# A change to a kernel

A Trainium2 kernel in Tile for eight cores. Each change is traced through the code before it is run; then its result is given, and at the end why.

## The inputs

From the reference program:

~~~python
D_MODEL = 1024
BATCH = 1
SEQ = 512
DEPTH = 1
MIX_W = 1024
CONV_K = 3
CONV_GROUPS = 8
N_HEADS = 16
HEAD_DIM = 64
N_KV = 4
HPG = N_HEADS // N_KV
KV_W = N_KV * HEAD_DIM
L_CMP = 32
STRIDE_CMP = 16
CMP_HIDDEN = 128
L_SEL = 64
N_SEL_BLOCKS = 16
WINDOW = 512
Q_BLOCK = 16
CHUNK = 128
GM_GROUPS = 8
GM_GW = MIX_W // GM_GROUPS
N_BRANCH = 3
EPS = 1e-6
NEG = -1e30
A_OFF = 0
A_COLS = 4 * MIX_W
B_OFF = A_OFF + A_COLS
B_COLS = 2 * MIX_W + 6 * KV_W + 3 * N_HEADS
C_OFF = B_OFF + B_COLS
C_COLS = 3 * MIX_W
G_OFF = C_OFF + C_COLS
G_COLS = N_BRANCH * D_MODEL
IN_COLS = G_OFF + G_COLS
kernel_name = "hybrid_conv_nsa_gmlp_gated_block"
_first_inputs = setup_float32
_narrow_inputs = setup_float32
~~~

The reference program's inputs, by name, type and shape, before any split over the cores:

~~~text
x: bfloat16 [1, 512, 1024]
c: bfloat16 [1, 1024]
g_pre: bfloat16 [1, 1024]
g_post: bfloat16 [1, 1024]
w_ada: bfloat16 [1, 1024, 3072]
b_ada: bfloat16 [1, 3072]
w_in: bfloat16 [1, 1024, 13872]
conv_w: bfloat16 [1, 3, 1024]
conv_b: bfloat16 [1, 1024]
pos_ck: bfloat16 [1, 32, 64]
w_ck1: bfloat16 [1, 2048, 128]
w_ck2: bfloat16 [1, 128, 64]
pos_cv: bfloat16 [1, 32, 64]
w_cv1: bfloat16 [1, 2048, 128]
w_cv2: bfloat16 [1, 128, 64]
ln_g: bfloat16 [1, 1024]
ln_b: bfloat16 [1, 1024]
w_s: bfloat16 [1, 8, 128, 128]
b_s: bfloat16 [1, 8, 128]
w_br: bfloat16 [1, 3, 1024, 1024]
w_out: bfloat16 [1, 1024, 1024]
~~~

## The kernel

This version passes the check below. Lines that stand in the diff are not repeated here, as marked.

~~~python
import numpy as np
from contextlib import ExitStack
from concourse import mybir
import concourse.bass as bass
AF = mybir.ActivationFunctionType
ALU = mybir.AluOpType
AX = mybir.AxisListType
BF = mybir.dt.bfloat16
F32 = mybir.dt.float32
ET = mybir.EngineType
G8 = [list(range(8))]
BIG = 1e30
EPS = 1e-6
def input_shard_spec():
    r8 = ("core_a", "core_b", "hbm")
    return {
        "c": (None, r8),
        "w_ada": (None, r8, None),
        "w_ck1": (None, None, "hbm"),
        "w_cv1": (None, None, "hbm"),
        "conv_w": (None, None, r8),
        "conv_b": (None, r8),
        "ln_g": (None, r8),
        "ln_b": (None, r8),
        "w_s": (None, r8, None, None),
        "b_s": (None, r8, None),
        "w_br": (None, None, None, r8),
    }
def kernel(tc, ins, outs):
    nc = tc.nc
    slopes = np.zeros((8, 128, 2), np.float32)
    for r in range(8):
        for h in range(2):
            slopes[r, :, h] = -(np.float32(2.0) ** np.float32(-8.0 * (2 * r + h + 1) / 16))
    slopes_d = nc.inline_tensor(slopes.reshape(8 * 128, 2), name="alibi_slopes")
    with ExitStack() as es:
        body(tc, nc, es, ins, outs, slopes_d)
def body(tc, nc, es, ins, outs, slopes_d):
    PE, V, S, G, SP = nc.tensor, nc.vector, nc.scalar, nc.gpsimd, nc.sync
    P = es.enter_context(tc.sbuf_pool(name="const", bufs=1))
    T = es.enter_context(tc.sbuf_pool(name="tmp", bufs=2))
    PP = es.enter_context(tc.psum_pool(name="pp", bufs=3))
    PS = es.enter_context(tc.psum_pool(name="psc", bufs=2))
    PT = es.enter_context(tc.psum_pool(name="ptr", bufs=2))
    PO = es.enter_context(tc.psum_pool(name="po", bufs=1))
    es.enter_context(tc.manual_schedule(engines={ET.PE, ET.Activation, ET.DVE, ET.SP}))
    def bank():
        return PP.tile([128, 512], F32, name="proj", tag="proj")
    def sb(shape, dtype, name):
        return P.tile(shape, dtype, name=name)
    wi = ins["w_in"][0].rearrange("(k p) c -> p k c", p=128)
    x2 = sb([64, 1024], BF, "x2")
    cT = sb([128, 1], BF, "cT")
    rows = sb([40, 128], BF, "rows")
    chr_ = sb([6, 128], BF, "chr_")
    slp = sb([128, 2], F32, "slp")
    wada = sb([128, 3072], BF, "wada")
    SP.dma_start(out=wada[:, 0:2048], in_=ins["w_ada"][0, :, 0:2048])
    SP.dma_start(out=cT[:], in_=ins["c"][0].rearrange("(p o) -> p o", o=1))
    apid = S.partition_id()
    S.dma_start(out=x2[:], in_=ins["x"][0, bass.ds(apid * 64, 64), :])
    vpid = V.partition_id()
    dum = sb([128, 2], F32, "dum")
    V.memset(dum[:], 0.0)
    S.activation(dum[:, 1:2], dum[:, 0:1], AF.Gelu_apprx_tanh)
    SP.dma_start(out=rows[0:24, :], in_=ins["b_ada"][0].rearrange("(j p) -> j p", p=128))
    SP.dma_start(out=rows[24:32, :], in_=ins["g_pre"][0].rearrange("(j p) -> j p", p=128))
    SP.dma_start(out=rows[32:40, :], in_=ins["g_post"][0].rearrange("(j p) -> j p", p=128))
    pid = SP.partition_id()
    g = pid // 2
    def wpart(t, c0, cols, off, dyn):
        return SP.dma_start(out=t[:, :, c0:c0 + cols], in_=wi[:, :, bass.ds(dyn + off, cols)])
    def wblock(off, name):
# ... lines 74 to 82 stand in the diff
    G.memset(ones[:], 1.0)
    ident = sb([128, 128], BF, "ident")
    G.affine_select(out=ident[:], in_=ones[:], pattern=[[-1, 128]], base=0, channel_multiplier=1, compare_op=ALU.is_equal, fill=0.0)
    mhalf = sb([128, 4], F32, "mhalf")
    G.memset(mhalf[:], -0.5)
    dmm = sb([128, 512], BF, "dmm")
    V.memset(dmm[:], 0.0)
    ss = sb([64, 2], F32, "ss")
    sqj = sb([64, 1024], BF, "sqj")
    ct2 = sb([128, 1], F32, "ct2")
    S.activation(ct2[:], cT[:], AF.Tanh, scale=0.5)
    sc_ = sb([128, 1], F32, "sc_")
    V.scalar_tensor_tensor(out=sc_[:], in0=ct2[:], scalar=1.0, in1=cT[:], op0=ALU.add, op1=ALU.mult)
    sc = sb([128, 1], BF, "sc")
    V.tensor_scalar_mul(sc[:], sc_[:], 0.5)
    S.activation(sqj[:, 0:512], x2[:, 0:512], AF.Square, accum_out=ss[:, 0:1])
    V.tensor_tensor_reduce(out=sqj[:, 512:1024], in0=x2[:, 512:1024], in1=x2[:, 512:1024], scale=1.0, scalar=1024 * EPS, op0=ALU.mult, op1=ALU.add, accum_out=ss[:, 1:2])
    pada = bank()
    for j in range(16):
        PE.matmul(pada[:, j:j + 1], wada[:, j * 128:(j + 1) * 128], sc[:], start=True, stop=True)
    adap = sb([128, 16], F32, "adap")
    rs = sb([64, 1], F32, "rs")
    V.tensor_scalar(out=rs[:], in0=ss[:, 0:1], scalar1=ss[:, 1:2], scalar2=1.0 / 1024, op0=ALU.add, op1=ALU.mult)
    adac = S.copy(adap[:], pada[:, 0:16])
    powi = G.tensor_tensor(out=rs[:], in0=rs[:], in1=mhalf[0:64, 0:1], op=ALU.pow)
    adag = sb([128, 8, 16], F32, "adag")
    prow = PT.tile([128, 1024], BF, name="prow", tag="tr")
    PE.transpose(prow[:, 0:40], rows[:], ident[0:40, 0:40])
    vecs = sb([128, 40], F32, "vecs")
    V.tensor_copy(vecs[:], prow[:, 0:40])
    def warm(n):
        for i in range(n):
            dps = PP.tile([128, 512], F32, name="dps", tag="proj")
            PE.matmul(dps[:], dmm[:, 0:128], dmm[:], start=True, stop=True)
    warm(2)
    dh = sb([64, 64], BF, "dh")
    dl = sb([64, 64], BF, "dl")
    V.tensor_scalar_mul(dh[:], ident[0:64, 0:64], rs[:])
    V.scalar_tensor_tensor(out=dl[:], in0=ident[0:64, 0:64], scalar=rs[:], in1=dh[:], op0=ALU.mult, op1=ALU.subtract)
    pxt = [PT.tile([128, 512], F32, name="pxt", tag="tr") for i in range(2)]
    for k in range(8):
        for j, d_ in enumerate((dh, dl)):
            PE.matmul(pxt[k // 4][:, (k % 4) * 64:(k % 4) * 64 + 64], x2[:, k * 128:(k + 1) * 128], d_[:], start=(j == 0), stop=(j == 1))
    ada = sb([128, 24], F32, "ada")
    Am = sb([128, 8], F32, "Am")
    hs = [sb([128, 4, 64], BF, "hs%d" % i) for i in range(2)]
    xg = [sb([128, 4, 8, 64], BF, "xg%d" % i) for i in range(2)]
    with tc.collective(replica_groups=G8, shared_outs=[adag[:], xg[0][:], xg[1][:]], sems=3) as cc:
        trig = []
        i1 = cc.remote_dma_broadcast_einops(adag[:], adap[:], remote_sem=cc.sems[0], repeat="R p f -> S p R f")
        cc.wait_inc(cc.sems[0], i1, acquire=[adag[:]])
        V.tensor_reduce(out=ada[:, 0:16], in_=adag[:].rearrange("p r j -> p j r"), axis=AX.X, op=ALU.add)
        V.tensor_tensor(out=ada[:, 0:16], in0=ada[:, 0:16], in1=vecs[:, 0:16], op=ALU.add)
        V.scalar_tensor_tensor(out=Am[:], in0=ada[:, 8:16], scalar=1.0, in1=vecs[:, 24:32], op0=ALU.add, op1=ALU.mult)
        for i in range(2):
            for k in range(4):
                src = pxt[i][:, k * 64:k * 64 + 64]
                kk = 4 * i + k
                if i:
                    S.activation(hs[i][:, k, :], src, AF.Identity, scale=Am[:, kk:kk + 1], bias=ada[:, kk:kk + 1])
                else:
                    V.tensor_scalar(out=hs[i][:, k, :], in0=src, scalar1=Am[:, kk:kk + 1], scalar2=ada[:, kk:kk + 1], op0=ALU.mult, op1=ALU.add)
            i2 = cc.remote_dma_broadcast_einops(xg[i][:], hs[i][:], remote_sem=cc.sems[1 + i], repeat="R p k t -> S p k R t")
            trig.append(cc.last_trigger)
# ... lines 147 to 176 stand in the diff
    wsn = sb([128, 128], BF, "wsn")
    SP.dma_start(out=wsn[:], in_=ins["w_s"][0, 0])
# ... lines 179 to 202 stand in the diff
    distc = sb([128, 4, 32], F32, "distc")
    rowm = sb([128, 1], F32, "rowm")
    with tc.issue_after(trig[1].ins):
        G.iota(dist[:], pattern=[[1, 512]], base=-384, channel_multiplier=-1, allow_small_or_imprecise_dtypes=True)
        G.iota(distc[:], pattern=[[128, 4], [-16, 32]], base=-31, channel_multiplier=1, allow_small_or_imprecise_dtypes=True)
        G.memset(rowm[:], 1.0)
        G.affine_select(out=rowm[:], in_=rowm[:], pattern=[[0, 1]], base=-31, channel_multiplier=1, compare_op=ALU.is_ge, fill=0.0)
        swp = sb([128, 128], BF, "swp")
        G.tensor_copy(swp[:, 0:64], ident[:, 64:128])
        G.tensor_copy(swp[:, 64:128], ident[:, 0:64])
        for h in range(2):
            G.tensor_scalar(out=Tc[:, h], in0=distc[:], scalar1=slp[:, h:h + 1], scalar2=-1.0, op0=ALU.mult, op1=ALU.mult)
            G.affine_select(out=Tc[:, h], in_=Tc[:, h], pattern=[[128, 4], [-16, 32]], base=-31, channel_multiplier=1, compare_op=ALU.is_ge, fill=BIG)
        for h in range(2):
            G.tensor_scalar(out=Tb[:, h, :], in0=dist[:], scalar1=slp[:, h:h + 1], scalar2=None, op0=ALU.mult)
            G.affine_select(out=Tb[:, h, :], in_=Tb[:, h, :], pattern=[[-1, 512]], base=384, channel_multiplier=1, compare_op=ALU.is_ge, fill=BIG)
        G.memset(Tc[:, :, :, 31:32], BIG)
        onesb = sb([128, 128], BF, "onesb")
        G.memset(onesb[:], 1.0)
    def mmT(ps, w, ks=range(8)):
        for n in ks:
            PE.matmul(ps[:], w[:, n, :], hTk[n], start=(n == 0), stop=(n == 7))
    def projT(w):
# ... lines 226 to 231 stand in the diff
    ps = projT(wkk)
    S.copy(ka[:], ps[:])
    ps = projT(wq)
    pk2 = bank()
    PE.matmul(pk2[:], swp[:], ka[:], start=True, stop=True)
    S.mul(qT[:], ps[:], -0.125)
    V.tensor_copy(kb_[:], pk2[:])
    kx = {1: (ka, kb_), 2: (kb_, ka)}
    vnat = sb([128, 4, 128], BF, "vnat")
    gth = sb([128, 4, 6], F32, "gth")
    gco = sb([128, 4, 6], F32, "gco")
    for tt in range(4):
        ps = bank()
        for k in range(8):
            PE.matmul(ps[:, 0:134], hTk[k][:, tt * 128:(tt + 1) * 128], wn[:, k, :], start=(k == 0), stop=(k == 7))
        V.tensor_copy(vnat[:, tt, :], ps[:, 0:128])
        S.activation(gth[:, tt, :], ps[:, 128:134], AF.Tanh, scale=0.5)
    V.tensor_scalar(out=gco[:], in0=gth[:], scalar1=1.0, scalar2=0.25, op0=ALU.add, op1=ALU.mult)
# ... lines 250 to 319 stand in the diff
    sCv = sC[:].rearrange("p h q j -> p (h q) j")
    mC = sb([128, 8], F32, "mC")
    pCf = sb([128, 8, 32], F32, "pCf")
    lc = sb([128, 2, 4], F32, "lc")
# ... lines 324 to 333 stand in the diff
        for rp in range(4):
# ... lines 335 to 350 stand in the diff
        V.tensor_tensor(out=sCv, in0=sCv, in1=mC[:].unsqueeze(2).to_broadcast([128, 8, 32]), op=ALU.subtract)
    def cmp_exp():
        S.activation(pCf[:].rearrange("p a j -> p (a j)"), sCv.rearrange("p a j -> p (a j)"), AF.Exp, scale=-1.0)
    def cmp_weights():
        V.tensor_reduce(out=lcv, in_=pCf[:], axis=AX.X, op=ALU.add)
        V.reciprocal(lcv, lcv)
# ... lines 357 to 393 stand in the diff
            (r,) = cc.sems
            inc = cc.remote_dma_broadcast_einops(dst[:], src, remote_sem=r, repeat="R p f -> S p R f")
            cc.wait_inc(r, inc, acquire=[dst[:]])
            lasttrig.append(cc.last_trigger)
        return dst
    yg = {}
    lasttrig = []
    def post_b(ps):
        V.tensor_tensor(out=yAT[:], in0=ps[:], in1=cv[:], op=ALU.mult)
        yg[0] = allgather(yAT[:], "yAg", "a")
    def post_g(i):
# ... lines 405 to 411 stand in the diff
    gv_ = gco[:].rearrange("p q (h b) -> p q h b", b=3)
    po = PO.tile([128, 512], F32, name="po", tag="po")
    yBT = sb([128, 512], BF, "yBT")
    U = {}
    def scores(u):
        qt, b = units[u]
        L = (qt + 1) * 128
        sp = []
        for h in range(2):
            rr = slice(64 * h, 64 * h + 64)
            s_ = PS.tile([128, 512], F32, name="s_", tag="sc")
            PE.matmul(s_[:, 0:L], qT[rr, qt * 128:(qt + 1) * 128], kx[b][h][rr, 0:L], start=True, stop=True)
            sp.append(s_)
        st = [T.tile([128, 512], F32, name="st%d" % h) for h in range(2)]
        mn = T.tile([128, 2], F32, name="mn", bufs=3)
        for h in range(2):
            V.tensor_tensor_reduce(out=st[h][:, 0:L], in0=sp[h][:, 0:L], in1=Tb[:, h, 512 - L:512], scale=1.0, scalar=3.0e38,
                                   op0=ALU.add, op1=ALU.min, accum_out=mn[:, h:h + 1])
        U[u] = dict(st=st, mn=mn)
    def exps(u):
        qt, b = units[u]
        L = (qt + 1) * 128
        pe = [T.tile([128, 512], BF, name="pe%d" % h) for h in range(2)]
        for h in range(2):
            S.activation(pe[h][:, 0:L], U[u]["st"][h][:, 0:L], AF.Exp, scale=-1.0, bias=U[u]["mn"][:, h:h + 1], accum_out=lsum[:, qt, h * 3 + b:h * 3 + b + 1])
        U[u]["pe"] = pe
    def coefs(u):
        qt, b = units[u]
        cf = T.tile([128, 2], F32, name="cf", bufs=3)
        V.reciprocal(cf[:], lv[:, qt, :, b])
# ... lines 442 to 448 stand in the diff
        L = (qt + 1) * 128
        pts = [T.tile([128, 512], BF, name="pts%d" % h) for h in range(2)]
        for h in range(2):
            ptp = PT.tile([128, 512], F32, name="ptp", tag="tr")
            for kb in range(qt + 1):
                PE.matmul(ptp[:, kb * 128:(kb + 1) * 128], U[u]["pe"][h][:, kb * 128:(kb + 1) * 128], U[u]["dg"][:, h, :], start=True, stop=True)
            if h == 1 and qt >= 2:
                V.tensor_copy(pts[h][:, 0:L], ptp[:, 0:L])
            else:
                S.copy(pts[h][:, 0:L], ptp[:, 0:L])
        U[u]["pts"] = pts
    def pvs(u):
        qt, b = units[u]
        qs = slice(qt * 128, (qt + 1) * 128)
        for kb in range(qt + 1):
            for h in range(2):
                PE.matmul(po[64 * h:64 * h + 64, qs], vnat[:, kb, (b - 1) * 64:b * 64], U[u]["pts"][h][:, kb * 128:(kb + 1) * 128],
                          start=(b == 1 and kb == 0), stop=False, skip_group_check=True)
    wmT = sb([128, 128], BF, "wmT")
    mv = sb([128, 4, 2], F32, "mv")
    rsd = sb([128, 4], F32, "rsd")
    vn = sb([128, 4, 128], BF, "vn")
    Rb = sb([128, 128], F32, "Rb")
    yCT = sb([128, 512], BF, "yCT")
    spt = sb([128, 4, 128], F32, "spt")
    def c_prep():
        pws = PT.tile([128, 1024], BF, name="pws", tag="tr")
        PE.transpose(pws[:, 0:128], wsn[:], ident[:])
        S.copy(wmT[:], pws[:, 0:128])
        G.affine_select(out=wmT[:], in_=wmT[:], pattern=[[1, 128]], base=0, channel_multiplier=-1, compare_op=ALU.is_ge, fill=0.0)
    def c_norm():
        bc = sb([128, 4, 8, 6], F32, "bc")
        G.tensor_copy(bc[:], bsg[:].rearrange("p r (t s) -> p t r s", t=4))
        for tt in range(4):
            V.bn_aggr(mv[:, tt, :], bc[:, tt].rearrange("p r s -> p (r s)"))
        V.tensor_scalar(out=rsd[:], in0=mv[:, :, 1], scalar1=EPS, scalar2=None, op0=ALU.add)
        G.tensor_tensor(out=rsd[:], in0=rsd[:], in1=mhalf[:], op=ALU.pow)
    def c_vn():
        for tt in range(4):
            V.tensor_scalar(out=vn[:, tt, :], in0=gv[:, tt, :], scalar1=mv[:, tt, 0:1], scalar2=rsd[:, tt:tt + 1], op0=ALU.subtract, op1=ALU.mult)
    def c_spatial():
        prs = bank()
        PE.matmul(prs[:, 0:128], onesb[:], wmT[:], start=True, stop=True)
        psp = bank()
        for tt in range(4):
            PE.matmul(psp[:, tt * 128:(tt + 1) * 128], vn[:, tt, :], wmT[:], start=True, stop=True)
        V.scalar_tensor_tensor(out=Rb[:], in0=prs[:, 0:128], scalar=chf[:, 5:6], in1=bsb[:], op0=ALU.mult, op1=ALU.add)
        V.tensor_scalar_mul(Rb[:], Rb[:], 0.5)
        V.scalar_tensor_tensor(out=spt[:], in0=psp[:].rearrange("p (a f) -> p a f", a=4), scalar=chh[:, 4:5], in1=Rb[:].unsqueeze(1).to_broadcast([128, 4, 128]), op0=ALU.mult, op1=ALU.add)
        V.tensor_tensor(out=yCT[:], in0=spt[:].rearrange("p a f -> p (a f)"), in1=gu[:], op=ALU.mult)
        yg[2] = allgather(yCT[:], "yCg", "c")
    ggb = sb([128, 256], F32, "ggb")
    gg = sb([128, 8], F32, "gg")
    gh = sb([128, 8], BF, "gh")
    gl_ = sb([128, 8], BF, "gl_")
    gd = [sb([128, 8, 128], BF, "gd%d" % i) for i in range(2)]
    self4 = sb([128, 128], F32, "self4")
    with tc.issue_after(trig[1].ins):
        for q in range(4):
            G.tensor_tensor(out=self4[:, 32 * q:32 * q + 32], in0=ident[:, 0:32], in1=ident[:, 32:64], op=ALU.add)
            for j in (2, 3):
                G.tensor_tensor(out=self4[:, 32 * q:32 * q + 32], in0=self4[:, 32 * q:32 * q + 32], in1=ident[:, 32 * j:32 * j + 32], op=ALU.add)
    adap2 = sb([128, 8], F32, "adap2")
    adag2 = sb([128, 8, 8], F32, "adag2")
    def gate_sums():
        pa = bank()
        for j in range(8):
            PE.matmul(pa[:, j:j + 1], wada[:, 2048 + j * 128:2048 + (j + 1) * 128], sc[:], start=True, stop=True)
        S.copy(adap2[:], pa[:, 0:8])
        with tc.collective(replica_groups=G8, shared_outs=[adag2[:]], sems=1, stream="g") as cc:
            (r,) = cc.sems
            inc = cc.remote_dma_broadcast_einops(adag2[:], adap2[:], remote_sem=r, repeat="R p f -> S p R f")
            cc.wait_inc(r, inc, acquire=[adag2[:]])
    def gate_vec():
        V.tensor_reduce(out=gg[:], in_=adag2[:].rearrange("p r j -> p j r"), axis=AX.X, op=ALU.add)
        V.tensor_tensor(out=gg[:], in0=gg[:], in1=vecs[:, 16:24], op=ALU.add)
        V.tensor_tensor(out=gg[:], in0=gg[:], in1=vecs[:, 32:40], op=ALU.mult)
        G.tensor_copy(gh[:], gg[:])
        G.tensor_tensor(out=gl_[:], in0=gg[:], in1=gh[:], op=ALU.subtract)
        for i, v_ in enumerate((gh, gl_)):
            G.tensor_tensor(out=gd[i][:], in0=ident[:].unsqueeze(1).to_broadcast([128, 8, 128]), in1=v_[:].unsqueeze(2).to_broadcast([128, 8, 128]), op=ALU.mult)
    def gate_rows():
        pg = bank()
        for i in range(2):
            for q in range(4):
                PE.matmul(pg[32 * q:32 * q + 32, 0:256], onesb[:, 0:32], gd[i][:, 2 * q:2 * q + 2, :].rearrange("p a j -> p (a j)"),
                          start=(i == 0), stop=(i == 1), tile_position=(0, 32 * q), skip_group_check=True)
        S.copy(ggb[:], pg[:, 0:256])
    def seq(*fs):
        def f():
# ... lines 539 to 548 stand in the diff
        for j, i in ((0, 0), (1, 2)):
            for k in range(8):
                PE.matmul(ps[:, 256 * j:256 * j + 256], wbr[i][:, k, :], yg[i][:, k, 256 * h:256 * h + 256], start=(k == 0), stop=(k == 7))
        tm = sb([128, 512], F32, "tmac%d" % h)
        V.scalar_tensor_tensor(out=tm[:], in0=gtl[:, h, 0:2, :].rearrange("p a t -> p (a t)"), scalar=1.0, in1=ps[:], op0=ALU.add, op1=ALU.mult)
# ... lines 554 to 593 stand in the diff
        for k in range(8):
            PE.matmul(ps[:, 0:256], wbr[1][:, k, :], yg["b%d" % h][:, k, :], start=(k == 0), stop=(k == 7))
        tb = sb([128, 256], F32, "tb%d" % h)
        V.scalar_tensor_tensor(out=tb[:], in0=gtl[:, h, 2, :], scalar=1.0, in1=ps[:, 0:256], op0=ALU.add, op1=ALU.mult)
        mb = sb([128, 256], BF, "mb%d" % h)
        V.tensor_tensor(out=mb[:], in0=mg[h][:], in1=tb[:], op=ALU.add)
        mT[h] = sb([128, 8, 32], BF, "mT%d" % h)
        with tc.collective(replica_groups=G8, shared_outs=[mT[h][:]], sems=1, stream="m%d" % h) as cc:
            (r,) = cc.sems
            inc = cc.remote_dma_broadcast_einops(mT[h][:], mb[:].rearrange("p (s t) -> p s t", s=8), remote_sem=r, rearrange="R p S f -> S p R f")
            cc.wait_inc(r, inc, acquire=[mT[h][:]])
    fb = {}
    def outproj(h):
        pout = bank()
        for k in range(8):
            for q in range(4):
                PE.matmul(pout[32 * q:32 * q + 32, 0:256], mT[h][:, k, :], wo[:, k, 256 * q:256 * q + 256], start=(k == 0), stop=(k == 7),
                          tile_position=(0, 32 * q), skip_group_check=True)
        s2 = sb([128, 1], F32, "s2%d" % h)
        sqo = sb([128, 256], BF, "sqo%d" % h)
        S.activation(sqo[:], pout[:, 0:256], AF.Square, scale=0.5, accum_out=s2[:])
        ps2 = PS.tile([128, 512], F32, name="ps2", tag="sc")
        PE.matmul(ps2[:, 0:1], self4[:], s2[:], start=True, stop=True)
        r2 = sb([128, 1], F32, "r2%d" % h)
        V.tensor_scalar(out=r2[:], in0=ps2[:, 0:1], scalar1=1.0 / 1024, scalar2=EPS, op0=ALU.mult, op1=ALU.add)
        G.tensor_tensor(out=r2[:], in0=r2[:], in1=mhalf[:, 0:1], op=ALU.pow)
        pg2 = sb([128, 256], F32, "pg2%d" % h)
        V.scalar_tensor_tensor(out=pg2[:], in0=pout[:, 0:256], scalar=0.5, in1=ggb[:], op0=ALU.mult, op1=ALU.mult)
        fob = sb([128, 256], BF, "fob%d" % h)
        V.scalar_tensor_tensor(out=fob[:], in0=pg2[:], scalar=r2[:], in1=xr[h][:], op0=ALU.mult, op1=ALU.add)
        fg = sb([128, 8, 256], BF, "fg%d" % h)
        with tc.collective(replica_groups=G8, shared_outs=[fg[:]], sems=1, stream="f%d" % h) as cc:
            (r,) = cc.sems
            inc = cc.remote_dma_broadcast_einops(fg[:], fob[:], remote_sem=r, repeat="R p f -> S p R f")
            cc.wait_inc(r, inc, acquire=[fg[:]])
        fb[h] = fg
    def store(h):
        o = outs[0][0].rearrange("(h r t) c -> h t r c", h=2, t=32)[h]
        for q, e in ((0, SP), (1, S), (2, SP), (3, S)):
            e.dma_start(out=o[:, :, 256 * q:256 * q + 256], in_=fb[h][32 * q:32 * q + 32, :, :])
    branch_b(1)
    branch_ac(0)
    branch_b(0)
    outproj(1)
    outproj(0)
    store(1)
    store(0)
~~~

## The check

Each version is built for the chip and then run in the instruction-level simulator with its race detector on. The run must end, and the outputs must be finite and agree with the reference within bounds. A version can fail by a data race, a semaphore race, a deadlock, NaN or inf, wrong values, a read of memory that it has not written, or a refusal by the build. The simulator fills memory that was never written with NaN and refuses most reads of bytes that still belong to an earlier tile. Tile gives a tile its slot at its first write; tiles of one tag take their slots in the order in which the code first writes them, while other ready work may be reordered; a deadlock over slots is found when the kernel is built. The race detector takes semaphore waits and drains, with what follows from them, as order. Queue order serves between TensorE's matmuls and transposes, except in the row-tile case below; on another engine it does not order a compute instruction's write after an earlier compute instruction's read, whatever the distance. It also counts as data races, when nothing orders them, two engines on one PSUM bank and 32-partition quadrant, reads included; two matmuls from different row tiles of one tiling mode into one bank and quadrant; and two Pool instructions in which different Q7 cores both read or both write the same 16 partitions, the cores being counted from each operand's start partition. A wait on an engine's compute instruction covers its earlier compute instructions. Most reads of SBUF or PSUM bytes last written under another tensor's name are refused, padding included.

## Change 1, to the kernel above

~~~diff
--- before.py
+++ after.py
@@ -74,9 +74,7 @@
         t = sb([128, 8, 128], BF, name)
         wpart(t, 0, 128, off, pid * 128)
         return t
-    wkk = sb([128, 8, 128], BF, "wkk")
-    wpart(wkk, 0, 64, 5632, g * 64)
-    wpart(wkk, 64, 64, 6144, g * 64)
+    wCu = wblock(7728, "wCu")
     def after(d, dep, why):
         tc.add_manual_dep(d.ins, dep.ins.name, mybir.DependencyInfo(mybir.DependencyClass.Sync, mybir.DependencyReason.DATA), reason=why)
     ones = sb([128, 128], F32, "ones")
@@ -147,30 +145,33 @@
             cc.wait_inc(cc.sems[1 + i], i2, acquire=[xg[i][:]])
     warm(5)
     hTk = [xg[k // 4][:, k % 4].rearrange("p r t -> p (r t)") for k in range(8)]
-    wq = sb([128, 8, 128], BF, "wq")
-    after(wpart(wq, 0, 128, 4096, pid * 128), adac, "ada exchange first")
+    wCv = sb([128, 8, 128], BF, "wCv")
+    after(wpart(wCv, 0, 128, 8752, pid * 128), adac, "ada exchange first")
+    wkk = sb([128, 8, 128], BF, "wkk")
+    after(wpart(wkk, 0, 64, 5632, g * 64), trig[0], "x exchange first")
+    wpart(wkk, 64, 64, 6144, g * 64)
+    SP.dma_start(out=slp[:], in_=slopes_d[bass.ds(pid * 128, 128), :])
+    wq = wblock(4096, "wq")
     wn = sb([128, 8, 134], BF, "wn")
-    after(wpart(wn, 0, 64, 5888, g * 64), trig[0], "x exchange first")
+    wpart(wn, 0, 64, 5888, g * 64)
     wpart(wn, 64, 64, 6400, g * 64)
     wpart(wn, 128, 6, 7680, pid * 6)
-    SP.dma_start(out=slp[:], in_=slopes_d[bass.ds(pid * 128, 128), :])
     wcv = sb([128, 8, 128], BF, "wcv")
     wpart(wcv, 0, 64, 5120, g * 64)
     wpart(wcv, 64, 64, 5376, g * 64)
     posr = sb([32, 128], BF, "posr")
     SP.dma_start(out=posr[:, 0:64], in_=ins["pos_ck"][0])
     SP.dma_start(out=posr[:, 64:128], in_=ins["pos_cv"][0])
-    wCv = wblock(8752, "wCv")
+    wCz = wblock(9776, "wCz")
     w1 = sb([128, 32, 64], BF, "w1")
     for j, n in ((0, "w_ck1"), (1, "w_cv1")):
         SP.dma_start(out=w1[64 * j:64 * j + 64, :, :], in_=ins[n][0].rearrange("(l d) h -> d l h", d=64))
-    wCu = wblock(7728, "wCu")
+    wz = wblock(6656, "wz")
     w2 = sb([128, 2, 128], BF, "w2")
     for a in range(2):
         SP.dma_start(out=w2[0:64, :, 64 * a:64 * a + 64], in_=ins["w_ck2"][0].rearrange("(s p) d -> p s d", p=64))
     SP.dma_start(out=w2[64:128, :, 0:64], in_=ins["w_cv2"][0].rearrange("(s p) d -> p s d", p=64))
-    wCz = wblock(9776, "wCz")
-    wz = wblock(6656, "wz")
+    SP.dma_start(out=wada[:, 2048:3072], in_=ins["w_ada"][0, :, 2048:3072])
     SP.dma_start(out=chr_[0:3, :], in_=ins["conv_w"][0])
     for j, n in ((3, "conv_b"), (4, "ln_g"), (5, "ln_b")):
         SP.dma_start(out=chr_[j:j + 1, :], in_=ins[n][0:1, :])
@@ -179,24 +180,24 @@
     bsb = sb([128, 128], BF, "bsb")
     SP.dma_start(out=bsb[:], in_=ins["b_s"][0, 0:1, :].to_broadcast([128, 128]))
     wA = {i: wblock(1024 * i, "wA%d" % i) for i in (1, 2, 3, 0)}
-    SP.dma_start(out=wada[:, 2048:3072], in_=ins["w_ada"][0, :, 2048:3072])
     wG = [wblock(10800 + 1024 * i, "wG%d" % i) for i in range(3)]
     wbr = {}
     for i in (0, 2, 1):
         wbr[i] = sb([128, 8, 128], BF, "wbr%d" % i)
         SP.dma_start(out=wbr[i][:], in_=ins["w_br"][0, i].rearrange("(k p) d -> p k d", p=128))
     xr = [sb([128, 256], BF, "xr%d" % h) for h in range(2)]
+    for h in (1, 0):
+        for q in range(4):
+            SP.dma_start(out=xr[h][32 * q:32 * q + 32, :], in_=ins["x"][0, bass.ds(pid * 32 + 256 * h, 32), 256 * q:256 * q + 256])
     wo = sb([128, 8, 1024], BF, "wo")
+    wov = ins["w_out"][0].rearrange("(k p) d -> p k d", p=128)
+    for q in range(2):
+        SP.dma_start(out=wo[:, 2 * q:2 * q + 2, :], in_=wov[:, 2 * q:2 * q + 2, :])
     def late_loads(dep):
-        for h in (1, 0):
-            for q in range(4):
-                d = SP.dma_start(out=xr[h][32 * q:32 * q + 32, :], in_=ins["x"][0, bass.ds(pid * 32 + 256 * h, 32), 256 * q:256 * q + 256])
-                if dep is not None:
-                    after(d, dep, "exchange first")
-                    dep = None
-            if h:
-                for q in range(4):
-                    SP.dma_start(out=wo[:, 2 * q:2 * q + 2, :], in_=ins["w_out"][0].rearrange("(k p) d -> p k d", p=128)[:, 2 * q:2 * q + 2, :])
+        for q in (2, 3):
+            d = SP.dma_start(out=wo[:, 2 * q:2 * q + 2, :], in_=wov[:, 2 * q:2 * q + 2, :])
+            if q == 2:
+                after(d, dep, "exchange first")
     Tb = sb([128, 2, 512], F32, "Tb")
     Tc = sb([128, 2, 4, 32], F32, "Tc")
     dist = P.tile([128, 512], F32, name="dist", tag="dist_tz")
@@ -226,6 +227,23 @@
         ps = bank()
         mmT(ps, w)
         return ps
+    ps = projT(wCu)
+    gu = sb([128, 512], F32, "gu")
+    S.activation(gu[:], ps[:], AF.Gelu_apprx_tanh)
+    psv = bank()
+    for tt in range(4):
+        for k in range(8):
+            PE.matmul(psv[:, tt * 128:(tt + 1) * 128], hTk[k][:, tt * 128:(tt + 1) * 128], wCv[:, k, :], start=(k == 0), stop=(k == 7))
+    gv = sb([128, 4, 128], F32, "gv")
+    S.activation(gv[:].rearrange("p a c -> p (a c)"), psv[:], AF.Gelu_apprx_tanh)
+    bst = sb([128, 24], F32, "bst")
+    for tt in range(4):
+        V.bn_stats(bst[:, tt * 6:tt * 6 + 6], gv[:, tt, :])
+    bsg = sb([128, 8, 24], F32, "bsg")
+    with tc.collective(replica_groups=G8, shared_outs=[bsg[:]], sems=1, stream="st") as cc:
+        (r,) = cc.sems
+        inc = cc.remote_dma_broadcast_einops(bsg[:], bst[:], remote_sem=r, repeat="R p f -> S p R f")
+        cc.wait_inc(r, inc, acquire=[bsg[:]])
     ka = sb([128, 512], BF, "ka")
     kb_ = sb([128, 512], BF, "kb_")
     qT = sb([128, 512], BF, "qT")
@@ -250,70 +268,13 @@
     gc0 = gco[:, 0, :].rearrange("p (h b) -> p h b", b=3)[:, :, 0]
     V.tensor_scalar_mul(gc0, gc0, rowm[:])
     kv = sb([128, 544], BF, "kv")
-    pposT = PT.tile([128, 1024], BF, name="pposT", tag="tr")
-    PE.transpose(pposT[:, 0:32], posr[:], ident[0:32, 0:32])
-    S.copy(kv[:, 0:16], pposT[:, 0:16])
-    S.copy(kv[:, 528:544], pposT[:, 16:32])
-    ps = projT(wcv)
-    V.tensor_copy(kv[:, 16:528], ps[:])
     kvv = kv[:].rearrange("p (j b) -> p b j", b=16)
-    psv = bank()
-    for tt in range(4):
-        for k in range(8):
-            PE.matmul(psv[:, tt * 128:(tt + 1) * 128], hTk[k][:, tt * 128:(tt + 1) * 128], wCv[:, k, :], start=(k == 0), stop=(k == 7))
-    gv = sb([128, 4, 128], F32, "gv")
-    S.activation(gv[:].rearrange("p a c -> p (a c)"), psv[:], AF.Gelu_apprx_tanh)
-    bst = sb([128, 24], F32, "bst")
-    for tt in range(4):
-        V.bn_stats(bst[:, tt * 6:tt * 6 + 6], gv[:, tt, :])
-    bsg = sb([128, 8, 24], F32, "bsg")
-    with tc.collective(replica_groups=G8, shared_outs=[bsg[:]], sems=1, stream="st") as cc:
-        (r,) = cc.sems
-        inc = cc.remote_dma_broadcast_einops(bsg[:], bst[:], remote_sem=r, repeat="R p f -> S p R f")
-        cc.wait_inc(r, inc, acquire=[bsg[:]])
-    ph = PO.tile([128, 512], F32, name="ph", tag="po")
-    for l in range(32):
-        a, b = l // 16, l % 16
-        for j in range(2):
-            rr = slice(64 * j, 64 * j + 64)
-            kw_ = dict(skip_group_check=True, tile_position=(64 * j, 64 * j))
-            c0 = 64 * a
-            PE.matmul(ph[rr, c0:c0 + 32], w1[rr, l, :], kvv[rr, b, 2 * a:2 * a + 32], start=(b == 0), stop=(b == 15), **kw_)
-    ps = projT(wCu)
-    gu = sb([128, 512], F32, "gu")
     hp = sb([128, 96], F32, "hp")
     hc = sb([128, 31], F32, "hc")
     hth = sb([128, 31], F32, "hth")
     hkv = sb([128, 32], BF, "hkv")
-    V.memset(hkv[:], 0.0)
-    V.tensor_copy(hp[:].rearrange("p (a f) -> p a f", f=32)[:, 0:3:2, :], ph[:, 0:128].rearrange("p (a f) -> p a f", f=64)[:, :, 0:32])
-    V.tensor_scalar(out=hc[:], in0=hp[:, 1:32], scalar1=hp[:, 0:1], scalar2=hp[:, 95:96], op0=ALU.add, op1=ALU.add)
-    V.tensor_tensor(out=hc[:], in0=hc[:], in1=hp[:, 64:95], op=ALU.add)
-    S.activation(hth[:], hc[:], AF.Tanh, scale=0.5)
-    V.scalar_tensor_tensor(out=hkv[:, 0:31], in0=hth[:], scalar=1.0, in1=hc[:], op0=ALU.add, op1=ALU.mult)
     hkg = sb([128, 8, 32], BF, "hkg")
-    with tc.collective(replica_groups=G8, shared_outs=[hkg[:]], sems=1, stream="h") as cc:
-        (r,) = cc.sems
-        inc = cc.remote_dma_broadcast_einops(hkg[:], hkv[:], remote_sem=r, repeat="R p f -> S p R f")
-        cc.wait_inc(r, inc, acquire=[hkg[:]])
-    S.activation(gu[:], ps[:], AF.Gelu_apprx_tanh)
-    tzc = P.tile([128, 512], F32, name="tzc", tag="dist_tz")
-    ps = projT(wCz)
-    S.activation(tzc[:], ps[:], AF.Tanh, scale=0.5)
-    V.scalar_tensor_tensor(out=tzc[:], in0=tzc[:], scalar=1.0, in1=ps[:], op0=ALU.add, op1=ALU.mult)
-    G.tensor_tensor(out=gu[:], in0=gu[:], in1=tzc[:], op=ALU.mult)
-    tzb = sb([128, 512], F32, "tzb")
-    szT = sb([128, 512], F32, "szT")
-    def post_zb(ps):
-        S.activation(tzb[:], ps[:], AF.Tanh, scale=0.5)
-        V.scalar_tensor_tensor(out=szT[:], in0=tzb[:], scalar=1.0, in1=ps[:], op0=ALU.add, op1=ALU.mult)
-    chf = sb([128, 6], F32, "chf")
-    chh = sb([128, 6], F32, "chh")
-    def vec_prep():
-        pch = PT.tile([128, 1024], BF, name="pch", tag="tr")
-        PE.transpose(pch[:, 0:6], chr_[:], ident[0:6, 0:6])
-        V.tensor_copy(chf[:], pch[:, 0:6])
-        V.tensor_scalar_mul(chh[:], chf[:], 0.5)
+    hsel = sb([128, 2, 32], BF, "hsel")
     kcm = sb([128, 32], BF, "kcm")
     vcm = sb([128, 64], BF, "vcm")
     sC = sb([128, 2, 4, 32], F32, "sC")
@@ -324,10 +285,55 @@
     lcv = lc[:].rearrange("p h q -> p (h q)")
     pC = sb([128, 2, 128], BF, "pC")
     PTc = sb([128, 2, 128], BF, "PTc")
-    ph_ = {}
+    oc = sb([128, 512], F32, "oc")
+    tzb = sb([128, 512], F32, "tzb")
+    szT = sb([128, 512], F32, "szT")
+    chf = sb([128, 6], F32, "chf")
+    chh = sb([128, 6], F32, "chh")
+    cdg = sb([128, 3, 128], BF, "cdg")
+    tzc = P.tile([128, 512], F32, name="tzc", tag="dist_tz")
+    cg = sb([128, 512], F32, "cg")
+    yc = sb([128, 514], BF, "yc")
+    with tc.issue_after(trig[1].ins):
+        G.memset(yc[:, 0:2], 0.0)
+        G.memset(hkv[:], 0.0)
+    cv = sb([128, 512], F32, "cv")
+    tz = sb([128, 512], F32, "tz")
+    yAT = sb([128, 512], BF, "yAT")
+    gtl = sb([128, 2, 3, 256], F32, "gtl")
+    GI = {0: 0, 2: 1, 1: 2}
+    keep = {}
+    def pos_prep():
+        pposT = PT.tile([128, 1024], BF, name="pposT", tag="tr")
+        PE.transpose(pposT[:, 0:32], posr[:], ident[0:32, 0:32])
+        S.copy(kv[:, 0:16], pposT[:, 0:16])
+        S.copy(kv[:, 528:544], pposT[:, 16:32])
+    def post_kcvc(ps):
+        S.copy(kv[:, 16:528], ps[:])
+    def compress():
+        ph = bank()
+        for l in range(32):
+            a, b = l // 16, l % 16
+            for j in range(2):
+                rr = slice(64 * j, 64 * j + 64)
+                PE.matmul(ph[rr, 64 * a:64 * a + 32], w1[rr, l, :], kvv[rr, b, 2 * a:2 * a + 32], start=(b == 0), stop=(b == 15),
+                          skip_group_check=True, tile_position=(64 * j, 64 * j))
+        keep["ph"] = ph
+    def compress_act():
+        ph = keep["ph"]
+        V.tensor_copy(hp[:].rearrange("p (a f) -> p a f", f=32)[:, 0:3:2, :], ph[:, 0:128].rearrange("p (a f) -> p a f", f=64)[:, :, 0:32])
+        V.tensor_scalar(out=hc[:], in0=hp[:, 1:32], scalar1=hp[:, 0:1], scalar2=hp[:, 95:96], op0=ALU.add, op1=ALU.add)
+        V.tensor_tensor(out=hc[:], in0=hc[:], in1=hp[:, 64:95], op=ALU.add)
+        S.activation(hth[:], hc[:], AF.Tanh, scale=0.5)
+    def compress_send():
+        V.scalar_tensor_tensor(out=hkv[:, 0:31], in0=hth[:], scalar=1.0, in1=hc[:], op0=ALU.add, op1=ALU.mult)
+        with tc.collective(replica_groups=G8, shared_outs=[hkg[:]], sems=1, stream="h") as cc:
+            (r,) = cc.sems
+            inc = cc.remote_dma_broadcast_einops(hkg[:], hkv[:], remote_sem=r, repeat="R p f -> S p R f")
+            cc.wait_inc(r, inc, acquire=[hkg[:]])
+    def compress_sel():
+        V.tensor_copy(hsel[:], hkg[:, bass.ds((vpid // 2) * 2, 2), :])
     def compress2():
-        hsel = sb([128, 2, 32], BF, "hsel")
-        V.tensor_copy(hsel[:], hkg[:, bass.ds((vpid // 2) * 2, 2), :])
         pk = bank()
         for s_ in range(2):
             PE.matmul(pk[:, 0:32], w2[0:64, s_, :], hsel[0:64, s_, :], start=(s_ == 0), stop=(s_ == 1), skip_group_check=True)
@@ -335,16 +341,17 @@
             for s_ in range(2):
                 PE.matmul(pk[32 * rp:32 * rp + 32, 64:128], hsel[64:128, s_, :], w2[64:128, s_, 0:64], start=(s_ == 0), stop=(s_ == 1),
                           tile_position=(64, 32 * rp), skip_group_check=True)
-        ph_[1] = pk
-    def compress2_act():
-        S.mul(kcm[:], ph_[1][:, 0:32], 0.5)
-        S.mul(vcm[:], ph_[1][:, 64:128], 0.5)
+        S.mul(kcm[:], pk[:, 0:32], 0.5)
+        S.mul(vcm[:], pk[:, 64:128], 0.5)
     def cmp_scores():
-        pcs = [PT.tile([128, 512], F32, name="pc", tag="tr") for h in range(2)]
+        pcs = [bank() for h in range(2)]
         for qt in range(4):
             for h in range(2):
                 rr = slice(64 * h, 64 * h + 64)
                 PE.matmul(pcs[h][:, qt * 32:qt * 32 + 32], qT[rr, qt * 128:(qt + 1) * 128], kcm[rr, :], start=True, stop=True)
+        keep["pcs"] = pcs
+    def cmp_soft():
+        pcs = keep["pcs"]
         for h in range(2):
             V.tensor_tensor(out=sC[:, h].rearrange("p q j -> p (q j)"), in0=pcs[h][:, 0:128], in1=Tc[:, h].rearrange("p q j -> p (q j)"), op=ALU.add)
         V.tensor_reduce(out=mC[:], in_=sCv, axis=AX.X, op=ALU.min)
@@ -357,37 +364,51 @@
         V.tensor_tensor(out=lc[:], in0=lc[:], in1=gco[:].rearrange("p q (h b) -> p b h q", b=3)[:, 0], op=ALU.mult)
         G.tensor_tensor(out=pC[:].rearrange("p h (q j) -> p (h q) j", j=32), in0=pCf[:], in1=lcv.unsqueeze(2).to_broadcast([128, 8, 32]), op=ALU.mult)
     def cmp_transposes():
-        ptc = PT.tile([128, 1024], BF, name="ptc", tag="tr")
-        for h in range(2):
-            PE.transpose(ptc[:, h * 128:(h + 1) * 128], pC[:, h, :], ident[:])
-        V.tensor_copy(PTc[:].rearrange("p h f -> p (h f)"), ptc[:, 0:256])
-    def cmp_out(qt):
-        qs = slice(qt * 128, (qt + 1) * 128)
-        for h in range(2):
-            PE.matmul(po[64 * h:64 * h + 64, qs], vcm[32 * qt:32 * qt + 32, :], PTc[32 * qt:32 * qt + 32, h, :],
-                      start=False, stop=True, tile_position=(32 * qt, 64 * h), skip_group_check=True)
-        V.tensor_tensor(out=yBT[:, qs], in0=po[:, qs], in1=szT[:, qs], op=ALU.mult)
-    cg = sb([128, 512], BF, "cg")
-    yc = sb([128, 514], F32, "yc")
-    with tc.issue_after(trig[1].ins):
-        G.memset(yc[:, 0:2], 0.0)
-    cv = sb([128, 512], F32, "cv")
-    tz = sb([128, 512], F32, "tz")
-    yAT = sb([128, 512], BF, "yAT")
-    gtl = sb([128, 2, 3, 256], F32, "gtl")
-    GI = {0: 0, 2: 1, 1: 2}
+        ptc = bank()
+        ptcb = PT.tile([128, 1024], BF, name="ptc", tag="tr")
+        for h in range(2):
+            PE.transpose(ptcb[:, h * 128:(h + 1) * 128], pC[:, h, :], ident[:])
+        S.copy(PTc[:].rearrange("p h f -> p (h f)"), ptcb[:, 0:256])
+    def cmp_out():
+        pc = bank()
+        for qt in range(4):
+            for h in range(2):
+                PE.matmul(pc[64 * h:64 * h + 64, qt * 128:(qt + 1) * 128], vcm[32 * qt:32 * qt + 32, :], PTc[32 * qt:32 * qt + 32, h, :],
+                          start=True, stop=True, tile_position=(32 * qt, 64 * h), skip_group_check=True)
+        S.copy(oc[:], pc[:])
+    yB32 = sb([128, 512], F32, "yB32")
+    def yb_finish(t):
+        hs_ = slice(256 * t, 256 * t + 256)
+        V.tensor_tensor(out=yB32[:, hs_], in0=po[:, hs_], in1=oc[:, hs_], op=ALU.add)
+        V.tensor_tensor(out=yBT[:, hs_], in0=yB32[:, hs_], in1=szT[:, hs_], op=ALU.mult)
+        yg["b%d" % t] = allgather(yBT[:, hs_], "yBg%d" % t, "b%d" % t)
+    def vec_prep():
+        pch = PT.tile([128, 1024], BF, name="pch", tag="tr")
+        PE.transpose(pch[:, 0:6], chr_[:], ident[0:6, 0:6])
+        S.copy(chf[:], pch[:, 0:6])
+        G.tensor_scalar(out=chh[:], in0=chf[:], scalar1=0.5, scalar2=None, op0=ALU.mult)
+        for j in range(3):
+            G.tensor_scalar(out=cdg[:, j, :], in0=ident[:], scalar1=chh[:, j:j + 1], scalar2=None, op0=ALU.mult)
+    def post_cz(ps):
+        S.activation(tzc[:], ps[:], AF.Tanh, scale=0.5)
+        V.scalar_tensor_tensor(out=tzc[:], in0=tzc[:], scalar=1.0, in1=ps[:], op0=ALU.add, op1=ALU.mult)
+        G.tensor_tensor(out=gu[:], in0=gu[:], in1=tzc[:], op=ALU.mult)
+    def post_zb(ps):
+        S.activation(tzb[:], ps[:], AF.Tanh, scale=0.5)
+        V.scalar_tensor_tensor(out=szT[:], in0=tzb[:], scalar=1.0, in1=ps[:], op0=ALU.add, op1=ALU.mult)
     def post_cg(ps):
         S.copy(cg[:], ps[:])
     def post_xin(ps):
         V.tensor_tensor(out=yc[:, 2:514], in0=ps[:], in1=cg[:], op=ALU.mult)
-        S.activation(cv[:], yc[:, 2:514], AF.Identity, scale=chh[:, 2:3], bias=chh[:, 3:4])
-        V.scalar_tensor_tensor(out=cv[:], in0=yc[:, 1:513], scalar=chh[:, 1:2], in1=cv[:], op0=ALU.mult, op1=ALU.add)
-        G.tensor_scalar(out=tz[:], in0=yc[:, 0:512], scalar1=chh[:, 0:1], scalar2=None, op0=ALU.mult)
-        G.tensor_tensor(out=cv[:], in0=cv[:], in1=tz[:], op=ALU.add)
+    def conv():
+        pcv = bank()
+        for j in range(3):
+            PE.matmul(pcv[:], cdg[:, j, :], yc[:, j:j + 512], start=(j == 0), stop=(j == 2))
+        keep["pcv"] = pcv
     def post_z(ps):
-        S.activation(tzb[:], ps[:], AF.Tanh, scale=0.5)
-        V.scalar_tensor_tensor(out=tzb[:], in0=tzb[:], scalar=1.0, in1=ps[:], op0=ALU.add, op1=ALU.mult)
-        G.tensor_tensor(out=cv[:], in0=cv[:], in1=tzb[:], op=ALU.mult)
+        S.activation(tz[:], ps[:], AF.Tanh, scale=0.5)
+        V.scalar_tensor_tensor(out=tz[:], in0=tz[:], scalar=1.0, in1=ps[:], op0=ALU.add, op1=ALU.mult)
+        V.scalar_tensor_tensor(out=cv[:], in0=keep["pcv"][:], scalar=chh[:, 3:4], in1=tz[:], op0=ALU.add, op1=ALU.mult)
     def allgather(src, name, stream):
         dst = sb([128, 8, src.shape[1]], BF, name)
         with tc.collective(replica_groups=G8, shared_outs=[dst[:]], sems=1, stream=stream) as cc:
@@ -405,7 +426,7 @@
         def f(ps):
             S.activation(gtl[:, :, GI[i], :], ps[:].rearrange("p (h t) -> p h t", h=2), AF.Tanh, scale=0.5)
         return f
-    fill = [(wz, post_zb), (wA[1], post_cg), (wA[2], post_xin), (wA[3], post_z), (wA[0], post_b)] + [(wG[i], post_g(i)) for i in range(3)]
+    fill = [(wcv, post_kcvc), (wCz, post_cz), (wz, post_zb), (wA[1], post_cg), (wA[2], post_xin), (wA[3], post_z), (wA[0], post_b)] + [(wG[i], post_g(i)) for i in range(3)]
     units = [(qt, b) for qt in (3, 2, 1, 0) for b in (1, 2)]
     lsum = sb([128, 4, 6], F32, "lsum")
     lv = lsum[:].rearrange("p q (h b) -> p q h b", b=3)
@@ -442,7 +463,7 @@
         V.tensor_tensor(out=cf[:], in0=cf[:], in1=gv_[:, qt, :, b], op=ALU.mult)
         dg = T.tile([128, 2, 128], BF, name="dg", bufs=3)
         for h in range(2):
-            V.tensor_scalar_mul(dg[:, h, :], ident[:], cf[:, h:h + 1])
+            G.tensor_scalar(out=dg[:, h, :], in0=ident[:], scalar1=cf[:, h:h + 1], scalar2=None, op0=ALU.mult)
         U[u]["dg"] = dg
     def transp(u):
         qt, b = units[u]
@@ -539,10 +560,6 @@
             for x in fs:
                 x()
         return f
-    def yb1():
-        cmp_out(3)
-        cmp_out(2)
-        yg["b1"] = allgather(yBT[:, 256:512], "yBg1", "b1")
     mg = {}
     def branch_ac(h):
         ps = bank()
@@ -554,40 +571,46 @@
         ta = sb([128, 256], F32, "ta%d" % h)
         V.tensor_tensor(out=ta[:], in0=tm[:, 0:256], in1=tm[:, 256:512], op=ALU.add)
         mg[h] = ta
-    early = {1: compress2_act, 2: cmp_exp, 3: seq(cmp_weights, c_norm), 4: c_vn, 7: gate_vec}
-    mid = {0: seq(vec_prep, compress2), 1: seq(cmp_scores, c_prep), 4: gate_sums, 5: c_spatial}
-    late = {3: cmp_transposes, 4: yb1}
+    lead = {4: compress_sel}
+    early = {2: compress_act, 3: c_vn, 5: cmp_soft, 7: cmp_weights}
+    mid = {0: pos_prep, 1: seq(vec_prep, gate_sums), 2: seq(c_prep, c_norm), 4: compress2, 5: conv, 8: gate_rows}
+    end = {2: compress_send, 4: gate_vec, 6: cmp_exp}
+    late = {1: compress, 4: seq(cmp_scores, c_spatial), 7: cmp_transposes, 8: cmp_out}
     pend = None
-    for i in range(9):
+    nf = len(fill)
+    for i in range(nf):
+        if i in lead:
+            lead[i]()
         if i < 8:
             scores(i)
-            pf = bank()
-            mmT(pf, fill[i][0], range(0, 4))
+        if 0 < i < 9:
+            transp(i - 1)
+        pf = bank()
+        mmT(pf, fill[i][0], range(0, 4))
         if i in early:
             early[i]()
         if pend is not None:
             pend[0](pend[1])
         if i < 8:
             exps(i)
-        if i > 0:
-            transp(i - 1)
         if i in mid:
             mid[i]()
+        if 0 < i < 9:
+            pvs(i - 1)
+        mmT(pf, fill[i][0], range(4, 8))
         if i < 8:
-            mmT(pf, fill[i][0], range(4, 8))
             coefs(i)
-            pend = (fill[i][1], pf)
-        else:
-            gate_rows()
-            branch_ac(1)
-        if i > 0:
-            pvs(i - 1)
+        if i in end:
+            end[i]()
         if i in late:
             late[i]()
-    late_loads(lasttrig[-1])
-    cmp_out(1)
-    cmp_out(0)
-    yg["b0"] = allgather(yBT[:, 0:256], "yBg0", "b0")
+        pend = (fill[i][1], pf)
+        if i == 8:
+            yb_finish(1)
+            yb_finish(0)
+            late_loads(lasttrig[-1])
+    pend[0](pend[1])
+    branch_ac(1)
     mT = {}
     def branch_b(h):
         ps = bank()
~~~

### Trace

1. The hunks, in order.
 - Hunk 1: `wkk` leaves the early loads and `wCu` takes its place.
 - Hunk 2: weight loads are reordered on SP; `wCv`, then `wkk`, carry the manual dependences; the `wada` tail moves up.
 - Hunk 3: `xr` and half of `wo` load early; `late_loads` keeps `wo` quarters 2 and 3.
 - Hunk 4: the `wCu` and `wCv` projections and collective "st" move ahead of `ka`.
 - Hunk 5: the inline compression goes, including `ph` in tag "po"; buffers `hsel`, `oc`, `cdg`, `yB32` appear, and `yc` becomes BF while `cg` becomes F32.
 - Hunks 6 and 7: `pos_prep`, `compress`, `compress_act`, `compress_send`, `compress_sel` become functions; `ph`, `pk`, `pcs`, `pc`, `pcv` all take `bank()`, tag "proj". `cmp_scores` is split from `cmp_soft`.
 - Hunk 7 also: `cmp_out` writes one bank `pc` for all four `qt`; `yb_finish` adds `oc` to `po`; the convolution goes to PE.
 - Hunk 8: `fill` grows to 10 entries.
 - Hunk 9: `dg` is made on `G`.
 - Hunks 10 and 11: `yb1` goes; the loop has new tables `lead`, `early`, `mid`, `end`, `late`.

2. Loads (hunks 1 to 3). Does each weight have its bytes before its first read? `wkk`, `wq`, `wCu`, `wCv` are each written by a DMA into the named tile before `projT` or the `psv` loop reads it; Tile tracks that dependence. `slp` is loaded later but before the `G.tensor_scalar` that reads it in code order. `wo` is written in pairs of `k`: q 0,1 early and 2,3 in `late_loads`, which covers k 0 to 7. `lasttrig[-1]` exists because `yb_finish` has called `allgather` just before. Closed.

3. Projections in hunk 4. `ps` for `wCu`, then `psv`: two "proj" tiles, each read by one `S.activation` (and `bn_stats` reads `gv`, in SBUF). In the lines after, `ps` for `wq` and `pk2` are live together, two of three slots. Closed.

4. Operands. `G.tensor_scalar(out=dg..., in0=ident, scalar1=cf)` touches SBUF only, so the rule that GpSimd cannot reach PSUM is kept. The last instruction of `post_z`, which writes `cv`, has `keep["pcv"]` as its one PSUM input, with `tz` in SBUF. `yb_finish` has `po` in PSUM and `oc` in SBUF. The convolution has `cdg` BF and `yc` BF. `yc[:, 0:2]` is set by `G.memset` and 2:514 by `post_xin`. Legal.

5. `po` without a closing `stop=True`. `start=(b == 1 and kb == 0)` fires at each `qt`, in the order 3, 2, 1, 0, with branches 1 and 2 adjacent. The clear for qt 2 removes the bits of qt 3's columns, not the data, and qt 3 gets no more matmuls. The Trainium skill's PSUM page says `last_mm` has no observable effect. The sums hold; `skip_group_check=True` is set.

6. Slots of tag "proj", three buffers (`PP ... bufs=3`). A tile is freed when its last reader is done. Engines PE, Activation, DVE and SP stand in `tc.manual_schedule(engines={...})`, which by its name and arguments keeps their code order; Pool is absent.
 - i=0: `pf0`; `pos_prep` uses PT. One live.
 - i=1: `pf1`; `post_kcvc` frees `pf0`; `gate_sums` takes `pa`, freed by `S.copy`; `compress` takes `ph`. At the end: `pf1`, `ph`.
 - i=2: `pf2` is the third. `compress_act` frees `ph`, `post_cz` frees `pf1`. Fits.
 - i=3: `pf3`; `post_zb` frees `pf2`.

7. Trip i=4, the tightest. `pf4` is written. `pend` is `(post_cg, pf3)` and frees `pf3`. `mid[4]` is `compress2`: `pk` is read by two `S.mul` inside it and freed. `mmT(pf, ..., range(4, 8))` completes `pf4`, whose reader `post_xin` is called only in trip 5. Then `late[4]` is `seq(cmp_scores, c_spatial)`. `cmp_scores` does `pcs = [bank() for h in range(2)]` and its matmuls write both; nothing in it reads them, since the read moved to `cmp_soft`, `early[5]`. Live now: `pf4`, `pcs[0]`, `pcs[1]`, all three slots.

8. Next in the same `seq`, `c_spatial` does `prs = bank()` and `PE.matmul(prs[:, 0:128], onesb[:], wmT[:], ...)`. That first write needs a fourth slot. Which instruction can free one?
 - `pcs[0]` and `pcs[1]`: the `V.tensor_tensor` pair in `cmp_soft`, trip 5.
 - `pf4`: `V.tensor_tensor(out=yc[:, 2:514], in0=ps[:], ...)` in `post_xin`, trip 5.
 All of these are on `V`, and in code they come after `c_spatial`'s own `V.scalar_tensor_tensor(out=Rb[:], in0=prs[:, 0:128], ...)`.

9. Does that close into a cycle? The `prs` matmul waits for a slot; the slot waits for `cmp_soft` or `post_xin` on `V`; those wait in `V`'s fixed order behind the `Rb` instruction; `Rb` waits for the `prs` matmul. PE cannot pass the matmul either, and `pf5` comes after it in the tag's order. Even one slot freed would not be enough, since `psp` needs another. Could `V` reorder to run `cmp_soft` first? Only if DVE were not held in code order, and DVE is named in the manual set. The cycle stands, and a slot deadlock is found at the build.

10. The remaining trips. i=5: `conv` leaves `pf5`, `pcv`; i=6 adds `pf6`, then `post_z` frees two. i=7: `cmp_transposes` calls `ptc = bank()` but never writes it, so by the first-write rule it takes no slot; `ptcb` is used. i=8: `pf8`, `pg` freed by `S.copy`, then `pc`. No further slot trouble.

11. `cmp_out` itself. The matmuls carry `tile_position=(32 * qt, 64 * h)` and all write `pc`. For h=0, qt 0 and qt 1 are row tiles 0 and 32, of one size (32 rows by 64 columns), into partitions 0 to 63 of the same bank. Before, a `V` read of `po` stood between successive `qt`, and the bank-level dependence on it separated them. Now nothing does. The skill's PSUM page states that different row tiles may not access one bank at the same time and that software must order them. So this is a second fault, a data race, but it needs a kernel that builds and runs. `compress` by contrast puts its row tiles 0 and 64 into different quadrants.

12. Other reads. `hsel` is filled in `lead[4]`, after `compress_send` in `end[2]`; `gtl` halves are complete before `branch_ac(1)`, because the last `pend` runs before it; `yg["b1"]` and `yg["b0"]` are both set in trip 8. Closed.

13. Ranking. The slot cycle over "proj" in trip 4 (three live tiles, `prs` the fourth) is met at the build, before anything runs. The row-tile race on `pc` would be met only in the simulator. The forecast is a deadlock; the remaining doubt is whether the manual order really holds DVE, in which case the race would come first.

Verdict before the run: it deadlocks (chance of passing: 2 in 100).

### Result

The version deadlocked.

~~~text
concourse.bass_interp.DeadlockException: Deadlock detected!
Tile proj_915 (needed by I-916, InstMatmult from kernel.py::512) is waiting for a slot of tag 'proj' (without tag= or offset=, a tile's tag is its name) of pool 'pp' (bufs=3); all of that tag's slots are held by proj_859, proj_905, proj_906.
If the tiles on a line above must be live at the same time, raise bufs= for their tag or give some of them another tag.
Core 0, ins I-918, InstMatmult from kernel.py::515 deadlocked waiting for instruction I-916, InstMatmult from kernel.py::512 to start in instruction I-918
Core 0, ins I-919, InstMatmult from kernel.py::515 deadlocked waiting for instruction I-918, InstMatmult from kernel.py::515 to start in instruction I-919
Core 0, ins I-919, InstMatmult from kernel.py::515 deadlocked waiting for instruction I-916, InstMatmult from kernel.py::512 to start in instruction I-919
Core 0, ins I-920, InstMatmult from kernel.py::515 deadlocked waiting for instruction I-919, InstMatmult from kernel.py::515 to start in instruction I-920
Core 0, ins I-921, InstMatmult from kernel.py::515 deadlocked waiting for instruction I-920, InstMatmult from kernels/tile_own_a
~~~

## Trying a fix

Steps 7 to 9 found it: `proj_915` is `prs`, I-916 its matmul, line 512; `proj_859` is trip 4's `pf`, `proj_905` and `proj_906` are `pcs`. The last line is cut. `c_spatial` must go first. Step 11's `pc` race needs order too; `ptc = bank()` is dead.

~~~diff
--- before.py
+++ after.py
@@ -365,5 +365,4 @@
         G.tensor_tensor(out=pC[:].rearrange("p h (q j) -> p (h q) j", j=32), in0=pCf[:], in1=lcv.unsqueeze(2).to_broadcast([128, 8, 32]), op=ALU.mult)
     def cmp_transposes():
-        ptc = bank()
         ptcb = PT.tile([128, 1024], BF, name="ptc", tag="tr")
         for h in range(2):
@@ -373,8 +372,9 @@
         pc = bank()
         for qt in range(4):
+            qs = slice(qt * 128, (qt + 1) * 128)
             for h in range(2):
                 PE.matmul(pc[64 * h:64 * h + 64, qt * 128:(qt + 1) * 128], vcm[32 * qt:32 * qt + 32, :], PTc[32 * qt:32 * qt + 32, h, :],
                           start=True, stop=True, tile_position=(32 * qt, 64 * h), skip_group_check=True)
-        S.copy(oc[:], pc[:])
+            S.copy(oc[:, qs], pc[:, qs])
     yB32 = sb([128, 512], F32, "yB32")
     def yb_finish(t):
@@ -572,9 +572,9 @@
         V.tensor_tensor(out=ta[:], in0=tm[:, 0:256], in1=tm[:, 256:512], op=ALU.add)
         mg[h] = ta
-    lead = {4: compress_sel}
-    early = {2: compress_act, 3: c_vn, 5: cmp_soft, 7: cmp_weights}
+    lead = {4: compress_sel, 5: cmp_soft}
+    early = {2: compress_act, 3: c_vn, 7: cmp_weights}
     mid = {0: pos_prep, 1: seq(vec_prep, gate_sums), 2: seq(c_prep, c_norm), 4: compress2, 5: conv, 8: gate_rows}
     end = {2: compress_send, 4: gate_vec, 6: cmp_exp}
-    late = {1: compress, 4: seq(cmp_scores, c_spatial), 7: cmp_transposes, 8: cmp_out}
+    late = {1: compress, 4: seq(c_spatial, cmp_scores), 7: cmp_transposes, 8: cmp_out}
     pend = None
     nf = len(fill)
~~~

In trip 4 `prs` and `psp` join `pf` in the three slots, and both are read inside `c_spatial` before `pcs` needs two. `cmp_soft` as `lead[5]` reads `pcs` before the next `pf` asks for a slot. In `cmp_out` each `S.copy` makes the next row tile's matmul wait through the bank dependence, as the old `V` read did. The remaining risk is a fault in the rest of the large change, which the deadlock hid. Chance of passing: 80 in 100.

The patched version passed the check.

The run confirms that the deadlock is gone; the patched version was not run on a chip. The patch cures the fault. "`c_spatial` must go first" is too strong: `pcs` could take `PT`, read within `cmp_scores`. No run tested alone the `lead[5]` move, the per-`qt` `S.copy` or the removal of the unwritten `ptc`. The patch gives up the row tiles' overlap in `cmp_out` and holds `scores(5)` on `V` behind `cmp_soft`.

## Why change 1 failed

The rule, from the kernel's `bufs=3` and the build's message, is that the live tiles of a tag may not exceed its `bufs`, and that a slot's release may not stand, on an in-order engine, behind an instruction that waits for that slot, directly or through another instruction. Before the change, `cmp_scores` took both `pcs` tiles from `PT`, tag "tr", and its own `V.tensor_tensor` pair read them at once, so they held no "proj" slot.

On a chip. The build stops while the instructions are being ordered, so no program exists and nothing reaches a chip.

The trace in hindsight. The forecast was right. Steps 7 to 9 decided it. Step 9 is wrong in "Even one slot freed would not be enough": `Rb` waits for the `prs` matmul, not for `psp`, so once it has read `prs` that slot serves `psp`; one freed slot suffices. Step 1 miscounts: `fill` is hunk 9, `dg` hunk 10, `yb1` hunk 11, the loop tables hunk 12; `cmp_out`, `yb_finish`, the convolution and `yB32` are in hunk 8, and `oc`, `cdg` and the new `yc` and `cg` in hunk 6. Step 2 is wrong if "`slp` is loaded later" means later than before: its load moved up, ahead of those of `wq` and `wn`. The deadlock agrees with DVE being held in code order. Step 11's row-tile race on `pc` was never seen in a run: the build stopped before it, and the patched version, which passed, has an `S.copy` between successive `qt`.

To carry over. When a change gives a tile another tag or moves its last reader later, count that tag's live tiles at the first write of each new tile up to that reader, and check whether the reader stands, on its in-order engine, behind an instruction that waits for the new tile.
